# Early Silu table warm-up on ScalarE and an earlier sum of h's squares on VectorE, in the first FFN panel

A Trainium2 kernel in raw Bass, reviewed for correctness before it was run.

## The reference

~~~python
import jax, jax.numpy as jnp
from jax import lax
import numpy as np
D_MODEL = 2048
BATCH = 1
SEQ = 256
DEPTH = 1
CHUNK = 64
HEAD_DIM = 64
A_Q_HEADS = D_MODEL // 2 // HEAD_DIM
A_KV_HEADS = A_Q_HEADS // 8
A_GROUP = A_Q_HEADS // A_KV_HEADS
A_WINDOW = 128
A_WINDOW_CHUNKS = A_WINDOW // CHUNK
B_HEADS = D_MODEL // 2 // HEAD_DIM
B_LEFT_CHUNKS = 8
B_REL_CLIP = 256
T5_BUCKETS = 32
T5_MAX_DIST = 128
D_FF = -(-8 * D_MODEL // (3 * 256)) * 256
A_QW = A_Q_HEADS * HEAD_DIM
A_KVW = A_KV_HEADS * HEAD_DIM
B_W = B_HEADS * HEAD_DIM
IN_COLS = A_QW + 2 * A_KVW + 3 * B_W + 2 * D_MODEL
EPS = 1e-6
NEG = -1e30
kernel_name = 'hybrid_swa_sink_chunk_relbias_block'
def rms_norm(x, g):
    xf = x.astype(jnp.float32)
    y = xf * lax.rsqrt(jnp.mean(xf * xf, axis=-1, keepdims=True) + EPS)
    return (y * g.astype(jnp.float32)).astype(x.dtype)
def chunk_band(t, n_left):
    nc = t.shape[1]
    pad = [(0, 0)] * t.ndim
    pad[1] = (n_left, 0)
    tp = jnp.pad(t, pad)
    return jnp.concatenate([tp[:, s:s + nc] for s in range(n_left + 1)], axis=2)
def band_valid(n_chunks, n_left):
    c = jnp.arange(n_chunks)[:, None]
    j = jnp.arange((n_left + 1) * CHUNK)[None, :]
    return (c - n_left) * CHUNK + j >= 0
def band_rel(n_left):
    i = np.arange(CHUNK)[:, None]
    j = np.arange((n_left + 1) * CHUNK)[None, :]
    return j - n_left * CHUNK - i
def t5_bucket(rel):
    nb = T5_BUCKETS // 2
    max_exact = nb // 2
    ret = (rel > 0).astype(np.int32) * nb
    n = np.abs(rel)
    large = max_exact + (np.log(np.maximum(n, 1) / max_exact) / np.log(T5_MAX_DIST / max_exact) * (nb - max_exact)).astype(np.int32)
    large = np.minimum(large, nb - 1)
    return (ret + np.where(n < max_exact, n, large)).astype(np.int32)
def mixer_a(q, k, v, q_g, k_g, sink, t5_bias):
    b, s, _ = q.shape
    nc = s // CHUNK
    n_left = A_WINDOW_CHUNKS - 1
    q = rms_norm(q.reshape(b, s, A_Q_HEADS, HEAD_DIM), q_g).reshape(b, nc, CHUNK, A_KV_HEADS, A_GROUP, HEAD_DIM)
    k = rms_norm(k.reshape(b, s, A_KV_HEADS, HEAD_DIM), k_g).reshape(b, nc, CHUNK, A_KV_HEADS, HEAD_DIM)
    v = v.reshape(b, nc, CHUNK, A_KV_HEADS, HEAD_DIM)
    k_band = chunk_band(k, n_left)
    v_band = chunk_band(v, n_left)
    logits = jnp.einsum('bcqhgd,bckhd->bhgcqk', q, k_band).astype(jnp.float32) * HEAD_DIM ** -0.5
    bucket = t5_bucket(band_rel(n_left))
    bias = t5_bias.astype(jnp.float32)[bucket]
    bias = jnp.transpose(bias, (2, 0, 1)).reshape(A_KV_HEADS, A_GROUP, 1, CHUNK, -1)
    valid = band_valid(nc, n_left)[:, None, :]
    logits = jnp.where(valid, logits + bias, NEG)
    sink_logit = jnp.broadcast_to(sink.astype(jnp.float32).reshape(A_KV_HEADS, A_GROUP, 1, 1, 1), logits.shape[:-1] + (1,))
    probs = jax.nn.softmax(jnp.concatenate([logits, sink_logit], axis=-1), axis=-1)[..., :-1]
    o = jnp.einsum('bhgcqk,bckhd->bcqhgd', probs.astype(v_band.dtype), v_band)
    return o.reshape(b, s, A_QW)
def mixer_b(q, k, v, q_g, k_g, rel_bias):
    b, s, _ = q.shape
    nc = s // CHUNK
    n_left = B_LEFT_CHUNKS
    q = rms_norm(q.reshape(b, s, B_HEADS, HEAD_DIM), q_g).reshape(b, nc, CHUNK, B_HEADS, HEAD_DIM)
    k = rms_norm(k.reshape(b, s, B_HEADS, HEAD_DIM), k_g).reshape(b, nc, CHUNK, B_HEADS, HEAD_DIM)
    v = v.reshape(b, nc, CHUNK, B_HEADS, HEAD_DIM)
    k_band = chunk_band(k, n_left)
    v_band = chunk_band(v, n_left)
    logits = jnp.einsum('bcqhd,bckhd->bhcqk', q, k_band).astype(jnp.float32) * HEAD_DIM ** -0.5
    idx = np.clip(band_rel(n_left), -B_REL_CLIP, B_REL_CLIP) + B_REL_CLIP
    bias = rel_bias.astype(jnp.float32)[:, idx][:, None]
    valid = band_valid(nc, n_left)[:, None, :]
    logits = jnp.where(valid, logits + bias, NEG)
    probs = jax.nn.softmax(logits, axis=-1)
    o = jnp.einsum('bhcqk,bckhd->bcqhd', probs.astype(v_band.dtype), v_band)
    return o.reshape(b, s, B_W)
def setup_inputs(seed: int = 0) -> dict:
    key = jax.random.key(seed)
    ks = jax.random.split(key, 17)
    def nrm(k, shape, scale):
        return jax.random.normal(k, shape, jnp.float32) * scale
    return {
        'x': nrm(ks[0], (BATCH, SEQ, D_MODEL), 1.0),
        'norm_mix_g': 1.0 + nrm(ks[1], (DEPTH, D_MODEL), 0.02),
        'w_in': nrm(ks[2], (DEPTH, D_MODEL, IN_COLS), D_MODEL ** -0.5),
        'q_norm_a': 1.0 + nrm(ks[3], (DEPTH, HEAD_DIM), 0.02),
        'k_norm_a': 1.0 + nrm(ks[4], (DEPTH, HEAD_DIM), 0.02),
        'sink_a': nrm(ks[5], (DEPTH, A_Q_HEADS), 1.0),
        't5_bias': nrm(ks[6], (T5_BUCKETS, A_Q_HEADS), 0.3),
        'q_norm_b': 1.0 + nrm(ks[7], (DEPTH, HEAD_DIM), 0.02),
        'k_norm_b': 1.0 + nrm(ks[8], (DEPTH, HEAD_DIM), 0.02),
        'rel_bias_b': nrm(ks[9], (DEPTH, B_HEADS, 2 * B_REL_CLIP + 1), 0.3),
        'w_branch_a': nrm(ks[10], (DEPTH, A_QW, D_MODEL), A_QW ** -0.5),
        'w_branch_b': nrm(ks[11], (DEPTH, B_W, D_MODEL), B_W ** -0.5),
        'w_out': nrm(ks[12], (DEPTH, D_MODEL, D_MODEL), D_MODEL ** -0.5),
        'norm_ffn_g': 1.0 + nrm(ks[13], (DEPTH, D_MODEL), 0.02),
        'w_ffn_gate': nrm(ks[14], (DEPTH, D_MODEL, D_FF), D_MODEL ** -0.5),
        'w_ffn_up': nrm(ks[15], (DEPTH, D_MODEL, D_FF), D_MODEL ** -0.5),
        'w_ffn_down': nrm(ks[16], (DEPTH, D_FF, D_MODEL), D_FF ** -0.5),
    }
def reference(x, norm_mix_g, w_in, q_norm_a, k_norm_a, sink_a, t5_bias, q_norm_b, k_norm_b, rel_bias_b, w_branch_a, w_branch_b, w_out, norm_ffn_g, w_ffn_gate, w_ffn_up, w_ffn_down):
    sizes = (A_QW, A_KVW, A_KVW, B_W, B_W, B_W, D_MODEL, D_MODEL)
    offsets = np.cumsum(sizes)[:-1].tolist()
    h = x
    for l in range(DEPTH):
        xn = rms_norm(h, norm_mix_g[l])
        proj = xn @ w_in[l]
        q_a, k_a, v_a, q_b, k_b, v_b, g_a, g_b = jnp.split(proj, offsets, axis=-1)
        o_a = mixer_a(q_a, k_a, v_a, q_norm_a[l], k_norm_a[l], sink_a[l], t5_bias)
        o_b = mixer_b(q_b, k_b, v_b, q_norm_b[l], k_norm_b[l], rel_bias_b[l])
        merged = jax.nn.sigmoid(g_a) * (o_a @ w_branch_a[l]) + jax.nn.sigmoid(g_b) * (o_b @ w_branch_b[l])
        h = h + merged @ w_out[l]
        hn = rms_norm(h, norm_ffn_g[l])
        h = h + (jax.nn.silu(hn @ w_ffn_gate[l]) * (hn @ w_ffn_up[l])) @ w_ffn_down[l]
    return h
_drawn_inputs = setup_inputs
def setup_inputs(seed=0):
    import zlib
    import numpy as np
    out = dict(_drawn_inputs(seed))
    spreads = {}
    factors = {'norm_mix_g': 8.0,
     'q_norm_a': 8.0,
     'k_norm_a': 8.0,
     'sink_a': 8.0,
     'q_norm_b': 8.0,
     'k_norm_b': 8.0,
     'norm_ffn_g': 3.788}
    for name, (base, spread) in spreads.items():
        noise = np.random.default_rng([zlib.crc32(name.encode()), seed]).standard_normal(out[name].shape)
        drawn = base * np.exp(spread * noise) if base else spread * noise
        out[name] = __import__('jax').numpy.asarray(drawn.astype(out[name].dtype))
    for name, factor in factors.items():
        out[name] = (out[name] * factor).astype(out[name].dtype)
    return out
~~~

## The kernel before

This version passed the check below.

Parts that the change does not touch are left out, as marked.

~~~python
from contextlib import ExitStack
import numpy as np
import concourse.bass as bass
from concourse import mybir
F32 = mybir.dt.float32
F32R = mybir.dt.float32r
ACT = mybir.ActivationFunctionType
ALU = mybir.AluOpType
AX = mybir.AxisListType
P = 128
COLS = 512
GROUP = COLS // P
HD = 64
PIECE_KT = 2
CHUNK_KT = 4
RAW_SLOTS = 4
SPLIT_SLOTS = 4
BIAS_SLOTS = 4
FF_BLOCKS = 4
UNIT_KT = 4
UNIT = UNIT_KT * COLS
HI_SLOTS = 4
LO_SLOTS = 3
QUAD_SLOTS = 6
EPS = 1e-6
NEG = -1e30
REL = 384
SPINS = (6, 6, 12, 4)
ORIGIN = 255
# ... lines 30 to 112 left out
class Panel:
# ... lines 114 to 120 left out
    def add_products(self):
        for name, raw in (("M1", "11"), ("M5", "11"), ("M6", "11"), ("M2", "21"), ("M7", "12"), ("M3", "22"),
                          ("M4", "21")):
            self.add_unit(name, raw, 0)
        rest = self.kts // UNIT_KT - 2
# ... lines 126 to 132 left out
    def a_done(self):
        return self.index("M2", "N0", "N1")
    @property
    def b_done(self):
        return self.index("M4", "N0", "N1")
    @property
    def c_done(self):
# ... lines 140 to 144 left out
FIRST_ORDER = ("O0", "O1", "M1", "O2", "M5", "O3", "M6", "M2", "M7", "N0", "M3", "N1", "M4")
ORDER = ("M1", "N2-", "M5", "N3-", "M6", "M2", "M7", "N0", "M3", "N1", "M4")
SHORT_ORDER = ("M1", "N2-", "M5", "N3-", "M6", "M2", "M7", "M3", "M4", "N0")
# ... lines 148 to 189 left out
def plan_loads(units, first_free):
# ... lines 191 to 200 left out
    def last_use(load):
        p = load.panel
        return {"11": lambda: p.unit["M4"].index - 0.5, "12": lambda: p.unit["M7"].index,
                "22": lambda: p.index("M3", "M7"), "21": lambda: p.unit["M4"].index}.get(
                    load.name, lambda: p.unit[load.name].index)()
    for load in loads:
# ... lines 207 to 215 left out
def build(nc, x, norm_mix_g, w_in, q_norm_a, k_norm_a, sink_a, t5_bias, q_norm_b, k_norm_b, rel_bias_b,
          w_branch_a, w_branch_b, w_out, norm_ffn_g, w_ffn_gate, w_ffn_up, w_ffn_down, onehot, out):
    _, S, D = x.shape
    T = S // P
    KT = D // P
    NB = D // COLS
    QA, QB = w_branch_a.shape[1], w_branch_b.shape[1]
    KVA = (w_in.shape[2] - QA - 3 * QB - 2 * D) // 2
    HA = QA // HD
    KVH = KVA // HD
    PAIRS = QA // P
    NATT = 2 * PAIRS
    NH = COLS // HD
    NG = 2 * KT + 4
    HP = P // 2
    assert T == 2 and KVA == P and QA == QB and HA == t5_bias.shape[1] and S == 4 * HD
    jobs, segments = plan(D, QA, KVA, QB)
    PIECES = jobs[-1].piece0 + jobs[-1].pieces
    last_out, panels = plan_panels(KT, w_ffn_gate.shape[2] // COLS, NB, PIECES)
    units = [u for panel in panels for u in panel.order]
    loads = plan_loads(units, [PIECES - 2 * RAW_SLOTS + 2 * slot + 2 for slot in range(RAW_SLOTS)] + [0, 1])
    SETS = 2 + max(j.set for j in jobs if j.set is not None)
    FIRST_OUT = next(j.piece0 for j in jobs if j.kind == "out")
# ... lines 239 to 242 left out
    with ExitStack() as ctx:
# ... lines 244 to 248 left out
        def at(name, shape, dt, offset):
            return nc.alloc_sbuf_tensor_at(name, shape, dt, offset=offset)
        def sb(name, shape, dt=F32):
            return at(name, shape, dt, take(int(np.prod(shape[1:])) * 4))
        def sem(name):
            return ctx.enter_context(nc.semaphore(name))
        o_raw = take(RAW_SLOTS * CHUNK_KT * COLS * 4)
        raw = at("raw", [P, RAW_SLOTS, CHUNK_KT * COLS], F32, o_raw)
        o_oT_hi = take(KT * S * 4)
        oT_hi = at("oT_hi", [P, KT, S], F32R, o_oT_hi)
        o_w_hi = take(SPLIT_SLOTS * PIECE_KT * COLS * 4)
        w_hi = at("w_hi", [P, SPLIT_SLOTS, PIECE_KT * COLS], F32R, o_w_hi)
        o_oT_lo = take(KT * S * 4)
        oT_lo = at("oT_lo", [P, KT, S], F32R, o_oT_lo)
        o_w_lo = take(SPLIT_SLOTS * PIECE_KT * COLS * 4)
        w_lo = at("w_lo", [P, SPLIT_SLOTS, PIECE_KT * COLS], F32R, o_w_lo)
        quad = [at(f"quad{i}", [P, UNIT], F32, o_raw + i * UNIT * 4) for i in range(QUAD_SLOTS - 1)]
        quad.append(at(f"quad{QUAD_SLOTS - 1}", [P, UNIT], F32, o_oT_lo))
        u_hi = [at(f"u_hi{i}", [P, UNIT], F32R, o_w_hi + (i - 1) * UNIT * 4) for i in range(HI_SLOTS - 1)]
        u_lo = [at(f"u_lo{i}", [P, UNIT], F32R, o_w_lo + (i - 1) * UNIT * 4) for i in range(LO_SLOTS)]
        assert o_raw + (QUAD_SLOTS - 1) * UNIT * 4 <= o_w_hi - UNIT * 4 and o_oT_lo + UNIT * 4 <= o_w_lo - UNIT * 4
        o_xT_hi = take(KT * S * 4)
        o_xT_lo = take(KT * S * 4)
        xT_hi = at("xT_hi", [P, KT, S], F32R, o_xT_hi)
        xT_lo = at("xT_lo", [P, KT, S], F32R, o_xT_lo)
        x21 = at("x21", [P, KT, S], F32, o_xT_hi)[:, 0:GROUP, P:2 * P]
        m5 = at("m5", [P, KT, S], F32, o_xT_hi)[:, 0:GROUP, P:2 * P]
        f21 = at("f21", [P, KT, S], F32, o_xT_lo)[:, 0:GROUP, P:2 * P]
        o_att = take(2 * KT * S * 4)
        qT = at("qT", [P, 3 * PAIRS, S], F32, o_att)
        kT_a = at("kT_a", [P, KVH, S], F32, o_att + 3 * PAIRS * S * 4)
        mT_hi = at("mT_hi", [P, KT, S], F32R, o_att)
        mT_lo = at("mT_lo", [P, KT, S], F32R, o_att + KT * S * 4)
        squares = at("squares", [P, T, D], F32, o_att)
        fT_hi = at("fT_hi", [P, KT, S], F32R, o_att)
        fT_lo = at("fT_lo", [P, KT, S], F32R, o_att + KT * S * 4)
        o_v = take(T * (QB + KVA) * 4)
        v_b = at("v_b", [P, T, QB], F32, o_v)
        v_a = at("v_a", [P, T, KVA], F32, o_v + T * QB * 4)
        t5_hot = at("t5_hot", [t5_bias.shape[0], REL], F32, o_v)
        table_sb = at("table_sb", [HA, REL], F32, o_v + REL * 4)
        g_rows = at("g_rows", [NG - KT, P], F32, o_v + 2 * REL * 4)
        bias = sb("bias", [P, BIAS_SLOTS, 2, 2 * P])
        h = at("h", [P, T, D], F32, o_v)
        fs_hi = at("fs_hi", [P, 4, COLS], F32R, o_v)
        fs_lo = at("fs_lo", [P, 4, COLS], F32R, o_v + 4 * COLS * 4)
        fs = at("fs", [P, 4, COLS], F32, o_v + 4 * COLS * 4)
        o_gate = take(T * D * 4)
        x_rows = at("x_rows", [P, T, D], F32, o_gate)
        gate_a = at("gate_a", [P, T, D], F32, o_gate)
        xs_hi = at("xs_hi", [P, 4, COLS], F32R, o_gate)
        xs_lo = at("xs_lo", [P, 4, COLS], F32R, o_gate + 4 * COLS * 4)
        xs = at("xs", [P, 4, COLS], F32, o_gate + 4 * COLS * 4)
        part = at("part", [P, T, 2 * COLS], F32, o_gate)
        o_stage = take(4 * 2 * 3 * P * 4)
        prob = at("prob", [P, 2, 2, 3 * P], F32, o_stage)
        probT = at("probT", [P, 2, 2, 3 * P], F32, o_stage + 2 * 2 * 3 * P * 4)
        side_a = at("side_a", [P, T, COLS], F32, o_stage)
        side_b = at("side_b", [P, T, COLS], F32, o_stage + T * COLS * 4)
        staged = at("staged", [P, T, COLS], F32, o_stage + 2 * T * COLS * 4)
        evac = at("evac", [P, T, COLS], F32, o_stage)
        u_hi.append(at(f"u_hi{HI_SLOTS - 1}", [P, UNIT], F32R, o_stage + T * COLS * 4))
        ident = sb("ident", [P, P])
        mix_rows = sb("mix_rows", [KT, P])
        g_col = sb("g_col", [P, NG])
        gq = sb("gq", [P, 2])
        sink = sb("sink", [P, HA])
        t5 = sb("t5", [t5_bias.shape[0], HA])
        minus_half = sb("minus_half", [P, T * NH])
        x_ss = sb("x_ss", [P, T])
        x_ms = sb("x_ms", [P, T])
        x_rs = sb("x_rs", [P, T])
        h_ss = sb("h_ss", [P, T, NB])
        h_sum = sb("h_sum", [P, T])
        h_ms = sb("h_ms", [P, T])
        h_rs = sb("h_rs", [P, T])
        q_ss = sb("q_ss", [P, T * NH])
        q_ms = sb("q_ms", [P, T * NH])
        q_rs = sb("q_rs", [P, T * NH])
        top_logit = sb("top_logit", [P, 2, 4])
        minus_top = sb("minus_top", [P, 2, 4])
        row_sum = sb("row_sum", [P, 2, 4])
        sink_gap = sb("sink_gap", [P, 2, 4])
        sink_exp = sb("sink_exp", [P, 2, 4])
        denom = sb("denom", [P, 2, 4])
        inv = sb("inv", [P, 2, 4])
        assert top[0] <= nc.sbuf_usable_end
        table = nc.dram_tensor("bias_table_a", [HA, REL], F32, kind="Internal").ap()
        bank = [ctx.enter_context(nc.psum_tensor(f"bank{i}", [P, COLS], F32)) for i in range(8)]
        S_BANK, T_BANK = 4, 6
        first_landed = [sem(f"first_landed{i}") for i in range(KT // PIECE_KT)]
        landed = [sem(f"landed{i}") for i in range(RAW_SLOTS)]
        hi_ready = sem("hi_ready")
        lo_ready = sem("lo_ready")
        piece_used = sem("piece_used")
        x_landed = [sem(f"x_landed{i}") for i in range(KT // PIECE_KT)]
        mix_landed = sem("mix_landed")
        g_landed = sem("g_landed")
        sink_landed = sem("sink_landed")
        t5_landed = sem("t5_landed")
        table_stored = sem("table_stored")
        bias_landed = [sem(f"bias_landed{i}") for i in range(BIAS_SLOTS)]
        h_landed = sem("h_landed")
        ident_ready = sem("ident_ready")
        masks_ready = sem("masks_ready")
        g_turned = sem("g_turned")
        g_ready = sem("g_ready")
        table_made = sem("table_made")
        table_copied = sem("table_copied")
        pool_step = sem("pool_step")
        dve_step = sem("dve_step")
        x_ss_ready = sem("x_ss_ready")
        x_rs_ready = sem("x_rs_ready")
        h_ss_ready = sem("h_ss_ready")
        h_sum_ready = sem("h_sum_ready")
        h_rs_ready = sem("h_rs_ready")
        x_turned = sem("x_turned")
        x_hi_ready = sem("x_hi_ready")
        scaled_ready = sem("scaled_ready")
        scaled_hi = sem("scaled_hi")
        xT_ready = sem("xT_ready")
        heads_ready = sem("heads_ready")
        q_ss_ready = sem("q_ss_ready")
        q_rs_ready = sem("q_rs_ready")
        heads_normed = sem("heads_normed")
        turned = sem("turned")
        qk_ready = sem("qk_ready")
        v_ready = sem("v_ready")
        scores_ready = sem("scores_ready")
        scores_read = sem("scores_read")
        top_ready = sem("top_ready")
        exp_ready = sem("exp_ready")
        prob_ready = sem("prob_ready")
        prob_turned = sem("prob_turned")
        probT_ready0 = sem("probT_ready0")
        probT_ready1 = sem("probT_ready1")
        o_summed = sem("o_summed")
        o_hi = sem("o_hi")
        o_ready = sem("o_ready")
        ga_ready = sem("ga_ready")
        ga_open = sem("ga_open")
        gb_open = sem("gb_open")
        branch_a_gated = sem("branch_a_gated")
        branch_b_gated = sem("branch_b_gated")
        merged = sem("merged")
        rows_hi = sem("rows_hi")
# ... lines 395 to 575 left out
        def _(pool):
            steps = [0]
            def in_order(ins):
                steps[0] += 1
                ins.then_inc(pool_step, 1)
                pool.wait_ge(pool_step, steps[0])
            in_order(nc.gpsimd.memset(ident[:], 0.0))
            nc.gpsimd.affine_select(out=ident[:], in_=ident[:], compare_op=ALU.not_equal, fill=1.0, base=0,
                                    pattern=[[-1, P]], channel_multiplier=1).then_inc(ident_ready, 1)
            in_order(nc.gpsimd.memset(minus_half[:], -0.5))
# ... lines 586 to 606 left out
            def store_h(n):
                cs = columns_of(n)
                pool.wait_ge(h_ready, n + 1)
                pool.dma_start(out_view[:, :, cs], h[:, :, cs]).then_inc(h_stored, 16)
            for n in range(NB - 1):
                store_h(n)
            def sum_q(panel):
# ... lines 614 to 622 left out
            for panel in panels:
                sum_q(panel)
                if panel.n == 0:
                    store_h(NB - 1)
                    pool.wait_ge(h_sum_ready, 1)
                    rsqrt(h_rs[:], h_ms[:], h_sum[:], D, T, h_rs_ready)
                    pool.wait_ge(h_stored, 16 * NB)
                if panel.prev is not None and panel.prev.kind == "down":
                    add_out(panel.prev, 0)
                    add_out(panel.prev, 1)
        @block.scalar
        def _(act):
            A = nc.scalar.activation
# ... lines 636 to 685 left out
            def follow(j, k):
# ... lines 687 to 706 left out
                if j.kind == "gb" and k == 3:
                    act.wait_ge(ga_ready, NB)
                    if not j.first:
                        act.wait_ge(merged, j.n)
# ... lines 711 to 746 left out
            act.wait_ge(ident_ready, 1)
            A(sink_gap[:, 0, :], ident[:, 0:4], ACT.Copy)
            def do_job(j):
                for k in range(j.pieces):
# ... lines 751 to 769 left out
            def unit_hi(u):
                panel, slot = u.panel, u.panel.slot[u.raw]
                if u.name in ("M5", "M6", "M4"):
                    act.wait_ge(sum_ready, sums(panel, {"M5": "P", "M6": "R", "M4": "Z"}[u.name]))
                elif u.name == "M7":
                    act.wait_ge(q_summed, 16 * (panel.n + 1))
# ... lines 776 to 778 left out
                if u.hi == HI_SLOTS - 1:
                    act.wait_ge(xT_ready, KT // PIECE_KT + NB)
                A(u_hi[u.hi][:], quad[slot][:], ACT.Copy).then_inc(hi_ready, 1)
            def gate_opened(panel, t):
# ... lines 783 to 786 left out
                    else:
                        act.wait_ge(turned, SETS + panel.col)
                    if panel.block and panel.block_slot == 0:
                        act.wait_ge(out_added1, 16 * downs_before(panel))
                else:
                    act.wait_ge(piece_used, panel.b_done + 1)
                A(side_a[:, t, :], (a_bank, b_bank)[t](panel)[:], ACT.Silu, scale=h_rs[:, t:t + 1]).then_inc(gate_ready, 1)
            def evacuate(panel, half, t):
                if t == 0:
                    if half:
                        act.wait_ge(out_added0, 16 * (panel.down + 1))
                    elif panel.prev.kind == "down":
                        act.wait_ge(out_added1, 16 * panel.down)
                    else:
                        act.wait_ge(turned, SETS + panel.prev.col + 1)
                if half:
                    act.wait_ge(piece_used, panel.c_done + 1)
                elif t:
                    act.wait_ge(piece_used, panel.b_done + 1)
                else:
                    act.wait_ge(a_summed, panel.n + 1)
                which = ((a_bank, b_bank), (c_bank, e_bank))[half][t]
                A(evac[:, t, :], which(panel)[:], ACT.Copy).then_inc((evacuated0, evacuated1)[half], 1)
            def copy_m5(panel):
                act.wait_ge(piece_used, panel.unit["M5"].index + 1)
                if panel.n:
                    act.wait_ge(e_seeded, panel.n)
                A(m5, by_group(e_bank(panel)[:]), ACT.Copy).then_inc(m5_copied, 1)
            def copy_m1(panel):
                act.wait_ge(piece_used, panel.unit["M1"].index + 1)
                before = panel.prev
                if before is None:
                    act.wait_ge(h_ready, NB - 1)
                elif before.kind == "gu":
                    act.wait_ge(gate_ready, T * (before.col + 1))
                else:
                    act.wait_ge(evacuated0, T * (before.down + 1))
                A(b_bank(panel)[:], a_bank(panel)[:], ACT.Copy).then_inc(m1_copied, 1)
            def hidden_hi(panel):
                act.wait_ge(turned, SETS + panel.col + 1)
                if panel.block_slot == 0:
                    if panel.block:
                        act.wait_ge(fs_ready, panel.block)
                    A(f21, by_group(bank[T_BANK + 1][:]), ACT.Copy).then_inc(f21_ready, 1)
                for t in range(1 if panel.block_slot == 0 else T):
                    A(fT_hi[:, groups(panel.block_slot), tokens(t)], by_group(bank[T_BANK + t][:]),
                      ACT.Copy).then_inc(rows_hi, 1)
            def forms_hi(panel):
                act.wait_ge(fs_summed, panel.block + 1)
                A(fs_hi[:], fs[:], ACT.Copy).then_inc(fs_hi_ready, 1)
            def squares_of(n):
                act.wait_ge(h_ready, n + 1)
                for t in range(T):
                    A(side_b[:, t, :], h[:, t, columns_of(n)], ACT.Square,
                      accum_out=h_ss[:, t, n:n + 1]).then_inc(h_ss_ready, 1)
            def first_unit(u):
                panel = panels[0]
                if u.name == "M6":
                    copy_m1(panel)
                if u.name == "M7":
                    copy_m5(panel)
                unit_hi(u)
                if u.name == "M1":
                    squares_of(NB - 2)
                if u.name == "M6":
                    scaled_to_hi(NB - 2)
                if u.name == "N0":
                    squares_of(NB - 1)
                if u.name == "M3":
                    scaled_to_hi(NB - 1)
            def next_unit(panel, u):
                before = panel.prev
                if u.name == "M6":
                    copy_m1(panel)
                if u.name == "M7":
                    copy_m5(panel)
                unit_hi(u)
                own = u.panel is panel
                if before.kind == "gu":
                    if u.name == "N2" and not own:
                        gate_opened(before, 0)
                    if u.name == "M5":
                        gate_opened(before, 1)
                    if u.name == ("N1" if "N1" in panel.unit else "M4"):
                        hidden_hi(before)
                    if u.name == "M4" and before.block_slot == 1:
                        forms_hi(before)
                else:
                    if u.name == "N2" and not own:
                        evacuate(before, 0, 0)
                    if u.name == "M5":
                        evacuate(before, 0, 1)
                    if u.name == "M4":
                        evacuate(before, 1, 0)
                        evacuate(before, 1, 1)
            for u in panels[0].order:
                first_unit(u)
            for panel in panels[1:]:
                for u in panel.order:
                    next_unit(panel, u)
        @block.vector
        def _(dve):
            V = nc.vector
            steps = [0]
            def in_order(ins):
                steps[0] += 1
                ins.then_inc(dve_step, 1)
                dve.wait_ge(dve_step, steps[0])
            def split_lo(j, k):
                p = j.piece0 + k
                dve.wait_ge(hi_ready, p + 1 + j.off)
                w = PIECE_KT * j.cols
                V.tensor_tensor(w_lo[:, p % SPLIT_SLOTS, 0:w],
                                raw[:, p // 2 % RAW_SLOTS, (p % 2) * w:(p % 2 + 1) * w],
                                w_hi[:, p % SPLIT_SLOTS, 0:w].bitcast(F32), ALU.subtract).then_inc(lo_ready, 1)
            def gained_to_lo(i):
                dve.wait_ge(x_hi_ready, i + 1)
                for c in range(2):
                    kt = 2 * i + c
                    ins = V.scalar_tensor_tensor(xT_lo[:, kt, :], bank[4 + i % 4][:, c * S:(c + 1) * S],
                                                 g_col[:, kt:kt + 1], xT_hi[:, kt, :].bitcast(F32),
                                                 ALU.mult, ALU.subtract)
                ins.then_inc(xT_ready, 1)
            def scale_h(n, sets):
                dve.wait_ge(turned, sets)
                if n:
                    dve.wait_ge(xT_ready, KT // PIECE_KT + n)
                g0 = KT + n * GROUP
                for t in range(T):
                    ins = V.tensor_tensor(by_group(staged[:, t, :]), by_group(bank[T_BANK + t][:]),
                                          g_col[:, g0:g0 + GROUP, None].to_broadcast([P, GROUP, P]), ALU.mult)
                ins.then_inc(scaled_ready, 1)
            def scaled_to_lo(n):
                dve.wait_ge(scaled_hi, n + 1)
                turn = "p k (t s) -> p t k s"
                ts = 1 if n == 0 else T
                V.tensor_tensor(xT_lo[:, groups(n), :].rearrange(turn, t=T)[:, 0:ts],
                                staged[:].rearrange("p t (k s) -> p t k s", k=GROUP)[:, 0:ts],
                                xT_hi[:, groups(n), :].bitcast(F32).rearrange(turn, t=T)[:, 0:ts],
                                ALU.subtract).then_inc(xT_ready, 1)
            def turned_to_lo(dst_hi, dst_lo, at_group, sets_before, ready):
# ... lines 928 to 1097 left out
            def seed_c(panel):
                dve.wait_ge(piece_used, panel.unit["M6"].index + 1)
                two_back = panel.prev.prev if panel.prev is not None else None
                if panel.n == 1:
                    dve.wait_ge(h_ready, NB)
                if two_back is not None and two_back.kind == "down":
                    dve.wait_ge(evacuated1, T * (two_back.down + 1))
                dve.wait_ge(m5_copied, panel.n + 1)
                V.tensor_tensor(by_group(c_bank(panel)[:]), m5, by_group(b_bank(panel)[:]),
                                ALU.subtract).then_inc(c_seeded, 1)
            def seed_e(panel):
                dve.wait_ge(piece_used, panel.unit["M7"].index + 1)
                V.tensor_tensor(by_group(e_bank(panel)[:]), m5, by_group(b_bank(panel)[:]),
                                ALU.subtract).then_inc(e_seeded, 1)
            def hidden(panel, t):
                if t:
                    dve.wait_ge(piece_used, panel.c_done + 1)
                else:
                    dve.wait_ge(c_summed, panel.n + 1)
                dve.wait_ge(gate_ready, T * panel.col + t + 1)
                V.scalar_tensor_tensor(side_a[:, t, :], (c_bank, e_bank)[t](panel)[:], h_rs[:, t:t + 1],
                                       side_a[:, t, :], ALU.mult, ALU.mult).then_inc(hidden_ready, 1)
            def hidden_lo(panel):
                top = [bank[T_BANK + t][:] for t in range(T)]
                first = panel.block_slot == 0
                dve.wait_ge(rows_hi, T * NB + hidden_turned(panel) + (1 if first else T))
                if first:
                    if panel.block == 0:
                        dve.wait_ge(h_stored, 16 * NB)
                    dve.wait_ge(f21_ready, panel.block + 1)
                    in_order(V.tensor_tensor(by_group(fs[:, 2, :]), by_group(top[0]), f21, ALU.subtract))
                if panel.block_slot == 1:
                    V.tensor_tensor(by_group(fs[:, 0, :]), f21, by_group(top[1]), ALU.subtract)
                    in_order(V.scalar_tensor_tensor(fs[:, 1, :], fs[:, 2, :], -1.0, top[1], ALU.mult, ALU.subtract))
                    V.tensor_tensor(fs[:, 3, :], fs[:, 1, :], top[0], ALU.add).then_inc(fs_summed, 1)
                for t in range(1 if first else T):
                    V.tensor_tensor(fT_lo[:, groups(panel.block_slot), tokens(t)], by_group(top[t]),
                                    fT_hi[:, groups(panel.block_slot), tokens(t)].bitcast(F32),
                                    ALU.subtract).then_inc(fT_ready, 1)
            def forms_lo(panel):
                dve.wait_ge(fs_hi_ready, panel.block + 1)
                V.tensor_tensor(fs_lo[:], fs[:], fs_hi[:].bitcast(F32), ALU.subtract).then_inc(fs_ready, 1)
            def add_last_to_h():
                dve.wait_ge(piece_used, last_out.unit[f"O{KT // UNIT_KT - 1}"].index + 1)
                for t in range(T):
                    cs = columns_of(NB - 1)
                    ins = V.tensor_tensor(h[:, t, cs], bank[2 + t][:], h[:, t, cs], ALU.add)
                ins.then_inc(h_ready, 1)
            def first_unit(u):
                panel = panels[0]
                unit_lo(u)
                if u.name == "O1":
                    dve.wait_ge(piece_used, PIECES)
                    add_to_h(jobs[-1], h_ready)
                if u.name == "M1":
                    sum_p(panel)
                if u.name == "M5":
                    sum_r(panel)
                if u.name == "O3":
                    scale_h(NB - 2, SETS - 1)
                if u.name == "M6":
                    scaled_to_lo(NB - 2)
                if u.name == "M2":
                    add_last_to_h()
                if u.name == "M7":
                    seed_c(panel)
                if u.name == "N0":
                    scale_h(NB - 1, SETS)
                if u.name == "M3":
                    seed_e(panel)
                    scaled_to_lo(NB - 1)
                    sum_z(panel)
                if u.name == "M4":
                    dve.wait_ge(h_ss_ready, T * NB)
                    V.tensor_reduce(h_sum[:], h_ss[:], AX.X, ALU.add).then_inc(h_sum_ready, 1)
            def next_unit(panel, u):
                before = panel.prev
                gu = before.kind == "gu"
                own = u.panel is panel
                unit_lo(u)
                if u.name == "M1":
                    sum_p(panel)
                if u.name == "N3" and not own or u.name == "M5" and "N3" not in before.unit:
                    sum_r(panel)
                if u.name == "M2":
                    sum_z(panel)
                    if gu:
                        hidden(before, 0)
                if u.name == "M7":
                    if gu:
                        hidden(before, 1)
                    seed_c(panel)
                if u.name == ("M4" if panel.prev.kind == "gu" and "N1" not in panel.unit else "M3"):
                    seed_e(panel)
                if gu and (u.name == ("N1" if "N1" in panel.unit else "M4")):
                    hidden_lo(before)
                if u.name == "M4" and gu and before.block_slot == 1:
                    forms_lo(before)
            for u in panels[0].order:
                first_unit(u)
            for panel in panels[1:]:
                for u in panel.order:
                    next_unit(panel, u)
            def add_part(half, t, col0=0, cols=COLS):
                sums = ((a_bank, b_bank), (c_bank, e_bank))[half][t](panels[-1])
                if cols < COLS and col0 == 0:
                    sums = bank[T_BANK]
                dst = part[:, t, half * COLS + col0:half * COLS + col0 + cols]
                V.tensor_tensor(dst, sums[:, col0:col0 + cols], dst, ALU.add).then_inc(tail_ready, 1)
            left = part[:, 1, COLS:COLS + COLS // 2]
            dve.wait_ge(part_landed, 16)
            dve.wait_ge(e_seeded, panels[-1].n + 1)
            V.tensor_tensor(left, e_bank(panels[-1])[:, 0:COLS // 2], left, ALU.add).then_inc(e_left_added, 1)
            dve.wait_ge(piece_used, max(panels[-1].a_done, panels[-1].b_done) + 1)
            add_part(0, 0)
            add_part(0, 1)
            dve.wait_ge(c_summed, panels[-1].n + 1)
            add_part(1, 0)
            dve.wait_ge(e_left_summed, 1)
            dve.wait_ge(e_left_added, 1)
            add_part(1, 1, 0, COLS // 2)
            dve.wait_ge(piece_used, panels[-1].c_done + 1)
            add_part(1, 1, COLS // 2, COLS // 2)
        @block.tensor
        def _(pe):
            M = nc.tensor.matmul
            turn = nc.tensor.transpose
            def turn_x(i):
                pe.wait_ge(x_landed[i], 16)
                if i >= 4:
                    pe.wait_ge(xT_ready, i - 3)
                for c in range(2):
                    for t in range(T):
                        col = (2 * i + c) * P
                        ins = turn(bank[4 + i % 4][:, c * S + t * P:c * S + (t + 1) * P], x_rows[:, t, col:col + P],
                                   ident[:])
                ins.then_inc(x_turned, 1)
            def spin(n):
                for _ in range(n):
                    turn(bank[7][:, 0:P], ident[:], ident[:])
            def turn_set(j):
                pe.wait_ge(*staged_for(j))
                src = h[:, :, columns(j)] if j.kind == "out" else staged
                for t in range(T):
                    for g in range(KVH if j.kind == "kv" else GROUP):
                        ins = turn(bank[T_BANK + t][:, g * P:(g + 1) * P], src[:, t, g * P:(g + 1) * P], ident[:])
                ins.then_inc(turned, 1)
            def scores(i):
# ... lines 1246 to 1258 left out
            def turn_probs(i):
# ... lines 1260 to 1262 left out
                for e in range(2):
                    for c in range(3):
                        cs = slice(c * P, (c + 1) * P)
                        ins = turn(bank[T_BANK + e][:, cs], prob[:, i % 2, e, cs], ident[:])
                ins.then_inc(prob_turned, 1)
            def values(i):
# ... lines 1269 to 1308 left out
            pe.wait_ge(mix_landed, 16)
            turn(bank[0][:, 0:KT], mix_rows[:], ident[0:KT, 0:KT]).then_inc(g_turned, 1)
            spin(SPINS[1])
            turn_x(0)
# ... lines 1313 to 1316 left out
            def do_job(j):
# ... lines 1318 to 1321 left out
                for k in range(j.pieces):
# ... lines 1323 to 1328 left out
                    if j.prev is None and k == 5:
                        pe.wait_ge(g_landed, 16 * 5)
                        pe.wait_ge(t5_landed, 32)
                        turn(bank[2][:, REL:REL + NG - KT], g_rows[:], ident[0:NG - KT, 0:NG - KT])
                        M(bank[2][0:HA, 0:REL], t5[:], t5_hot[:], start=True, stop=True).then_inc(table_made, 1)
                    if j.prev is not None and j.prev.set is not None:
# ... lines 1335 to 1363 left out
            def turn_hidden(panel):
# ... lines 1365 to 1368 left out
                else:
                    pe.wait_ge(scaled_ready, NB)
                for t in range(T):
                    for g in range(GROUP):
                        ins = turn(bank[T_BANK + t][:, g * P:(g + 1) * P], side_a[:, t, g * P:(g + 1) * P], ident[:])
                ins.then_inc(turned, 1)
            def turn_h(n):
                pe.wait_ge(h_ready, n + 1)
                pe.wait_ge(scaled_ready, n)
                for t in range(T):
                    for g in range(GROUP):
                        c0 = n * COLS + g * P
                        ins = turn(bank[T_BANK + t][:, g * P:(g + 1) * P], h[:, t, c0:c0 + P], ident[:])
                ins.then_inc(turned, 1)
            def out_unit(u):
                pe.wait_ge(lo_ready, u.index + 1)
                if u.kt0 == 0:
                    pe.wait_ge(h_ready, NB - 2)
                for t in range(T):
                    ins = product(u, bank[2 + t], *rows_of((mT_hi, mT_lo), u.kt0, t), u.kt0 == 0)
                ins.then_inc(piece_used, 1)
            def unit(u):
# ... lines 1391 to 1393 left out
                if u.name == "M1":
                    if before is None:
                        pe.wait_ge(h_ready, NB - 1)
                    elif before.kind == "gu":
                        pe.wait_ge(gate_ready, T * before.col + 1)
# ... lines 1399 to 1402 left out
                if u.name == "M5":
                    two_back = before.prev if before is not None else None
                    if panel.n == 1:
                        pe.wait_ge(h_ready, NB)
                    if two_back is not None and two_back.kind == "gu":
                        pe.wait_ge(hidden_ready, T * (two_back.col + 1))
# ... lines 1409 to 1424 left out
                if u.name == "M3":
                    pe.wait_ge(c_seeded, panel.n + 1)
                    ins = product(u, c_bank(panel), *combined(panel, 3), False)
                if u.name == "M4":
                    pe.wait_ge(e_seeded, panel.n + 1)
                    ins = product(u, b_bank(panel), *own(panel, UNIT_KT, 1), False)
                if u.name in ("N0", "N1", "N2", "N3"):
                    left_ready(panel, u.kt0 // GROUP)
                    top, bottom = (a_bank, b_bank) if u.name in ("N0", "N1") else (c_bank, e_bank)
                    ins = product(u, top(panel), *own(panel, u.kt0, 0), False)
                    if u.index == panel.a_done:
# ... lines 1436 to 1447 left out
            for u in panels[0].order:
# ... lines 1449 to 1452 left out
                if u.name == "M1":
                    turn_h(NB - 2)
                if u.name == "M2":
                    turn_h(NB - 1)
            for panel in panels[1:]:
                for u in panel.order:
# ... lines 1459 to 1461 left out
_INS = ["x", "norm_mix_g", "w_in", "q_norm_a", "k_norm_a", "sink_a", "t5_bias", "q_norm_b", "k_norm_b", "rel_bias_b",
# ... lines 1463 to 1471 left out
def kernel(**inputs):
# ... lines 1473 to 1476 left out
    for name in _INS + ["onehot"]:
        a = t5_one_hot() if name == "onehot" else np.ascontiguousarray(inputs[name])
        arrays[f"in_{name}"] = a
        args.append(nc.dram_tensor(f"in_{name}", a.shape, mybir.dt.from_np(a.dtype), kind="ExternalInput").ap())
    out = nc.dram_tensor("out", inputs["x"].shape, F32, kind="ExternalOutput").ap()
# ... lines 1482 to 1485 left out
~~~

## The change

The first gate activation of the FFN waits for the RMS factor `h_rs`, and it also pays for switching ScalarE to the Silu table. The change issues a tiny throw-away Silu on `ident` into a new scratch tile `h_warm`, right after the last `scaled_to_hi` of the first panel, so that the table is already active when the gate opens. It also moves the reduction of `h_ss` into `h_sum` from unit M4 to unit N1. GpSimd can then start the reciprocal root one unit sooner.

~~~diff
--- before.py
+++ after.py
@@ -320,8 +320,9 @@
         x_rs = sb("x_rs", [P, T])
         h_ss = sb("h_ss", [P, T, NB])
         h_sum = sb("h_sum", [P, T])
         h_ms = sb("h_ms", [P, T])
+        h_warm = sb("h_warm", [P, NB])
         h_rs = sb("h_rs", [P, T])
         q_ss = sb("q_ss", [P, T * NH])
         q_ms = sb("q_ms", [P, T * NH])
         q_rs = sb("q_rs", [P, T * NH])
@@ -853,8 +854,9 @@
                 if u.name == "N0":
                     squares_of(NB - 1)
                 if u.name == "M3":
                     scaled_to_hi(NB - 1)
+                    A(h_warm[:], ident[:, 0:NB], ACT.Silu)
             def next_unit(panel, u):
                 before = panel.prev
                 if u.name == "M6":
                     copy_m1(panel)
@@ -1166,9 +1168,9 @@
                 if u.name == "M3":
                     seed_e(panel)
                     scaled_to_lo(NB - 1)
                     sum_z(panel)
-                if u.name == "M4":
+                if u.name == "N1":
                     dve.wait_ge(h_ss_ready, T * NB)
                     V.tensor_reduce(h_sum[:], h_ss[:], AX.X, ALU.add).then_inc(h_sum_ready, 1)
             def next_unit(panel, u):
                 before = panel.prev
~~~

## The check

The check is the build for the chip, then a run in the instruction-level simulator with its race detector on. The run must end, and the outputs must be finite and agree with the reference within bounds. The ways it can end:

A. it passes
B. a data race: two accesses to the same memory (SBUF, PSUM or DRAM) that nothing orders, a PSUM bank conflict among them
C. a semaphore race: a wait that different increments can meet, or an increment or clear that is not ordered with a wait and can change what the wait sees
D. deadlock or hang: instructions wait on each other for ever, whether the build finds the cycle, the simulator stops, or the run times out
E. NaN or inf turns up in an output or on the way
F. wrong values: finite, but they differ from the reference by more than the check allows
G. a read of memory that was never written or still holds another tile's data, or an access out of bounds
H. the build refuses the kernel: no space, an operand or instruction that the hardware rules do not allow, or a check of the builder such as low-precision accumulation
I. the chip stops the program with an error

## The review, before the run

**The moved reduction: does it run exactly once?** Panel 0 follows `FIRST_ORDER`, which ends "... M7, N0, M3, N1, M4". With KT = 16, `rest = self.kts // UNIT_KT - 2` is 2, so N1 is a real unit of panel 0. It appears once and has no "-" suffix. `h_sum_ready` therefore still gets exactly one increment, matching `pool.wait_ge(h_sum_ready, 1)`.

**Deadlock at the new place.** VectorE now waits for `h_ss_ready >= T * NB` = 8 after `unit_lo(N1)`.
- The last two increments come from `squares_of(NB - 1)`, which ScalarE issues after `unit_hi(N0)`, ahead of M3 and N1.
- That call waits for `h_ready >= 4`. The fourth increment is `add_last_to_h()`, which VectorE issues at M2, before N1.
- `add_last_to_h` needs PE to finish O3, and O3 comes earlier still.
- ScalarE's M3 step needs `scale_h(NB - 1, SETS)` from VectorE's N0 step, also earlier.

Every edge points backwards in program order, so there is no cycle.

**Data ordering of `h_ss`, `h_sum` and `h_rs`.** ScalarE writes `h_ss` through `accum_out`, and each write increments `h_ss_ready`. VectorE waits for all eight. It writes `h_sum` and increments `h_sum_ready` on that same instruction. GpSimd waits before `rsqrt(h_rs[:], h_ms[:], h_sum[:], ...)`. No VectorE instruction between the old place and the new one touches `h_sum` or `h_ss`.

**Lost transitive ordering.** This place deserves the least trust. `h_sum_ready` used to imply that VectorE had passed `unit_lo(M4)`, and now it implies only N1.
- GpSimd's next work after the wait is `rsqrt` on small tiles, the `h_stored` wait, and `sum_q` of panel 1. The body of `sum_q` is left out. It should depend on panel 1's own loads and sums, which VectorE produces after panel 0's M4.
- ScalarE's `gate_opened` takes `h_rs` and writes `side_a`, at bytes 0 to 4096 of the stage area. The M4 split writes a `u_lo` slot inside the split buffers, so it does not overlap `side_a`.
- The completeness of the PSUM bank read by the gate comes from PE. VectorE's position at M4 never proved it.

No consumer visible here leaned on the old position.

**The warm-up instruction.** `A(h_warm[:], ident[:, 0:NB], ACT.Silu)` reads [128, 4] and writes [128, 4], since NB = 2048/512 = 4. ScalarE passed `act.wait_ge(ident_ready, 1)` long before, ahead of the `sink_gap` copy, and nothing shown writes `ident` again. `h_warm` has its own storage, one writer and no reader, so it needs no semaphore. Its inputs are 0 and 1, so the result is finite. Silu with a default bias is already used for `side_a`. The last `Square` is at N0, before the warm-up.

**Aliases.** `h_warm` comes from `sb`, not `at`, so it overlaps nothing. `u_hi[3]` overlaps `side_b` and `staged`, but its `xT_ready` wait is unchanged.

**Space.** The large areas total 209,920 bytes per partition through `o_stage`. Unrounded, the small tiles bring this to about 211,784, and the new tile adds 16. The Trainium skill's SBUF page leaves about 208 KiB, or 212,992 bytes, after the DMA scratch. Even if `take` rounded each tile to 64 bytes, the sum would be about 212,544. The starting offset is hidden, but a miss is unlikely. Later tiles move by 32 bytes with the rounding in `take`, which keeps fp32 alignment.

**Numerics.** The reduction has the same operands and the same operation, so the values are identical.

**Semaphores.** No semaphore is added. `hi_ready`, `lo_ready` and `dve_step` keep their increment counts, because neither changed instruction touches them.

Chances: A 95%, B 1.5%, C 0.5%, D 1%, E 0.3%, F 0.5%, G 0.3%, H 0.8%, I 0.1%.

Forecast: A

## The result

The version passed the check. It also gave the right result on a Trainium2 chip.

## An earlier try

An earlier version of this change failed with a data race:

~~~text
RaceCondition: Single-core race (core 0)
READ(h_ss_111) without proper synchronization with prior op WRITE(h_ss_111) which is Activation instruction #413, but this READ is only synchronized with Activation instructions through #412.
Prior Instruction I-1736 : ACT Activation wait:S[h_ready]>=4 out=[dt.float32@side_b_97_set:[[1024, 128], [1, 512]], dt.float32@h_ss_111_set+3:[[8, 128], [1, 1]]] in=[dt.float32@h_84_set+1536:[[4096, 128], [1, 512]], 0, 1, 0] func=ActivationFunctionType.Square  update:S[h_ss_ready]++1
Current Instruction I-1743 : ACT Activation out=[dt.float32@h_warm_114_set:[[4, 128], [1, 4]]] in=[dt.float32@h_ss_111_set:[[8, 128], [1, 4]], 0, 1, 0] func=ActivationFunctionType.Silu 
~~~

From that version to this one:

~~~diff
--- before.py
+++ after.py
@@ -849,19 +849,19 @@
                 unit_hi(u)
                 if u.name == "M1":
                     squares_of(NB - 2)
                 if u.name == "M6":
                     scaled_to_hi(NB - 2)
                 if u.name == "N0":
                     squares_of(NB - 1)
                 if u.name == "M3":
                     scaled_to_hi(NB - 1)
-                    A(h_warm[:], h_ss[:, 0, :], ACT.Silu)
+                    A(h_warm[:], ident[:, 0:NB], ACT.Silu)
             def next_unit(panel, u):
                 before = panel.prev
                 if u.name == "M6":
                     copy_m1(panel)
                 if u.name == "M7":
                     copy_m5(panel)
                 unit_hi(u)
                 own = u.panel is panel
                 if before.kind == "gu":
~~~

## Which parts matter

Each of these was run through the same check:

- the change without its part at lines 857 to 857 (from `def next_unit(panel, u):`) of the kernel before: passed the check
- the change without its part at lines 1170 to 1170 (from `if u.name == "M4":`) of the kernel before: passed the check

## Why

The change has three places that could break: what the warm-up reads, when VectorE may sum `h_ss`, and what later work is told through `h_sum_ready`.

**The warm-up's operand.** The final line is `A(h_warm[:], ident[:, 0:NB], ACT.Silu)`. GpSimd finishes `ident` with an `affine_select` that increments `ident_ready`. ScalarE passed `act.wait_ge(ident_ready, 1)` before its `sink_gap` copy, long before this point. Nothing printed writes `ident` afterwards, so no further wait is needed. `h_warm` comes from `sb`, has one writer and is read by nobody, so it needs no semaphore either.

The earlier try decides this place. It differed only in the input, `h_ss[:, 0, :]`, and failed with a race. That read covers columns 0 to 3 of token block 0. The message names the earlier write as `h_ss_111_set+3`, which is column 3 of that block. That is the `accum_out` of `squares_of(NB - 1)`, and the printed wait `h_ready>=4` agrees.

ScalarE wrote that element itself and issued the read later in its own program. The detector still counted the read as synchronized only "through #412", one instruction short of the write, #413. No printed ScalarE line waits on `h_ss_ready`; the wait shown is VectorE's. Program order on one engine did not count as order, although `scaled_to_hi(NB - 1)` stood between the two. A wait such as `act.wait_ge(h_ss_ready, T * NB)` should also have served (not run). Reading a settled constant avoids the need.

**The moved reduction.** VectorE runs `dve.wait_ge(h_ss_ready, T * NB)`, eight increments, before `V.tensor_reduce(h_sum[:], h_ss[:], AX.X, ALU.add)`. The last two come from ScalarE's `squares_of(NB - 1)`, issued after `unit_hi` of N0. That call needs `h_ready` at 4, and the fourth increment is VectorE's own `add_last_to_h()` at M2. In `FIRST_ORDER` the sequence is M2, M7, N0, M3, N1, M4, so VectorE has given that increment before it waits at N1.

Had the wait been placed before `add_last_to_h()`, for example at M1, VectorE would wait for squares that need its own later increment, and it would hang (not run). Had the reduction been hung on a unit that panel 0 does not have, `h_sum_ready` would never rise and GpSimd's `pool.wait_ge(h_sum_ready, 1)` would never end (not run). N1 stands once in `FIRST_ORDER`, and the passing run confirms that the branch is taken.

**What the signal still promises.** `h_sum_ready` is attached to the reduction itself. GpSimd's `rsqrt(h_rs[:], h_ms[:], h_sum[:], D, T, h_rs_ready)` therefore still reads finished data. Raised one unit earlier, it no longer says that VectorE has passed its M4 split. The race check found nothing that relied on that. The operands and operation of the sum are unchanged, so its values are too.

**The two parts are independent.** The kernel without the warm-up passed, and so did the kernel without the move. Neither part is propping up the other.

**Not settled.** No run shows a time, so whether the warm-up hides a table load or the earlier sum helps is unknown. The lines of `gate_opened` that would hold its wait for `h_rs`, and the body of `sum_q`, are left out. For those, the passing run is the evidence.

## On a chip

A simulator pass leaves open whether the values come out right on silicon; here a Trainium2 run gave the right result. The rejected `h_ss` read is not shown on a chip: the Trainium skill's page "VectorE: DVE Perf Modes" reports a ScalarE accumulator output read stale as the next op's `scale` operand without a semaphore, but says one intervening VectorE op removed the staleness in its measurements, so with `scaled_to_hi` in between the outcome is open.

## The review in hindsight

The forecast was right. Two steps decided it. The first was the trace "Every edge points backwards in program order, so there is no cycle", which placed `add_last_to_h` at M2 and the squares at N0 ahead of the new wait at N1. The second was the check that ScalarE had passed `ident_ready` "long before, ahead of the `sink_gap` copy". That is the property the earlier try lacked, since nothing ScalarE had waited for covered the last write, #413, of its `h_ss` input.

Ranking the lost transitive ordering as the least trusted place was reasonable, because the body of `sum_q` is left out. The earlier failure nevertheless came from the warm-up's operand.

One detail is loose: "The M4 split writes a `u_lo` slot inside the split buffers". `u_lo[0]` starts at `o_w_lo - UNIT * 4`, which is in the tail of `oT_lo`, before `w_lo`. The conclusion stands, since no `u_lo` slot reaches `o_stage`.

## What to carry to other kernels

A throw-away instruction still has real operands: give it an input whose producer the engine has already waited for, and an output of its own. On ScalarE or VectorE, a value the same engine wrote earlier, `accum_out` included, is not settled by program order; the race detector asks for a wait or an explicit drain. When a reduction and its signal move earlier, check that no increment it waits for depends on work the waiting engine issues after the new wait, and that the new branch is really taken exactly once.
